# Moving the expert-row GELU, the weight product and the first 24 value-row sums ahead of the value phase, with a matching change to the row-fetch pacing

A Trainium2 kernel in raw Bass, reviewed for correctness before it was run.

## The reference

~~~python
import jax, jax.numpy as jnp
from jax import lax
import numpy as np
D_MODEL = 1024
BATCH = 1
SEQ = 512
DEPTH = 1
DEC_BATCH = 1
DEC_SEQ = 32
PAST_LEN = 512
CHUNK = 64
MIX_WIDTH = D_MODEL
WIDTH_A = MIX_WIDTH // 2
WIDTH_B = MIX_WIDTH - WIDTH_A
IN_COLS = 3 * WIDTH_A + 2 * WIDTH_B
CONV_A = 3
CONV_B = 31
N_KEYS = 128
N_EXPERTS = N_KEYS * N_KEYS
PEER_HEADS = 8
PEER_TOPK = 16
D_KEY = 128
PEER_BLOCK = 128
EPS = 1e-6
kernel_name = 'hymba_style_conv_hybrid_peer_stream_step'
def rmsnorm(x, g):
    xf = x.astype(jnp.float32)
    y = xf * lax.rsqrt(jnp.mean(xf * xf, axis=-1, keepdims=True) + EPS)
    return (y * g.astype(jnp.float32)).astype(x.dtype)
def layernorm(x, g, b):
    xf = x.astype(jnp.float32)
    mu = jnp.mean(xf, axis=-1, keepdims=True)
    xc = xf - mu
    y = xc * lax.rsqrt(jnp.mean(xc * xc, axis=-1, keepdims=True) + EPS)
    return (y * g.astype(jnp.float32) + b.astype(jnp.float32)).astype(x.dtype)
def causal_dwconv(hist, x, w):
    k = w.shape[0]
    xp = jnp.concatenate([hist.astype(x.dtype), x], axis=1)
    y = lax.conv_general_dilated(xp, w[:, None, :].astype(x.dtype), window_strides=(1,), padding='VALID',
                                 dimension_numbers=('NWC', 'WIO', 'NWC'), feature_group_count=x.shape[-1])
    return y, xp[:, -(k - 1):]
def token_mixers(xn, hist_a, hist_b, w_in, conv_a_w, conv_b_w, conv_b_b, conv_norm_g, conv_norm_b,
                 out_norm_a_g, out_norm_b_g, w_out):
    proj = jnp.einsum('bld,de->ble', xn, w_in)
    h_a, c_a, b_a, v_b, g_b = jnp.split(
        proj, [WIDTH_A, 2 * WIDTH_A, 3 * WIDTH_A, 3 * WIDTH_A + WIDTH_B], axis=-1)
    conv_out_a, new_a = causal_dwconv(hist_a, c_a * h_a, conv_a_w)
    y_a = rmsnorm(b_a * conv_out_a, out_norm_a_g)
    glu = v_b * jax.nn.sigmoid(g_b)
    conv_out_b, new_b = causal_dwconv(hist_b, glu, conv_b_w)
    z = jax.nn.silu(layernorm(conv_out_b + conv_b_b.astype(glu.dtype), conv_norm_g, conv_norm_b))
    y_b = rmsnorm(z, out_norm_b_g)
    y = jnp.einsum('ble,ed->bld', jnp.concatenate([y_a, y_b], axis=-1), w_out)
    return y, new_a, new_b
def peer_tokens(xt, w_q, sub_keys, u_experts, v_experts):
    q = jnp.einsum('td,de->te', xt, w_q).reshape(xt.shape[0], PEER_HEADS, 2, D_KEY)
    s = jnp.einsum('thpc,hpkc->thpk', q, sub_keys).astype(jnp.float32)
    s1, i1 = lax.top_k(s[:, :, 0], PEER_TOPK)
    s2, i2 = lax.top_k(s[:, :, 1], PEER_TOPK)
    cand = (s1[..., :, None] + s2[..., None, :]).reshape(xt.shape[0], PEER_HEADS, PEER_TOPK * PEER_TOPK)
    top_s, j = lax.top_k(cand, PEER_TOPK)
    e = (jnp.take_along_axis(i1, j // PEER_TOPK, axis=-1) * N_KEYS
         + jnp.take_along_axis(i2, j % PEER_TOPK, axis=-1))
    gate = jax.nn.softmax(top_s, axis=-1).astype(xt.dtype)
    u = jnp.take(u_experts, e, axis=0)
    v = jnp.take(v_experts, e, axis=0)
    act = jax.nn.gelu(jnp.einsum('td,thkd->thk', xt, u), approximate=False)
    return jnp.einsum('thk,thkd->td', gate * act, v)
def peer(xn, w_q, sub_keys, u_experts, v_experts):
    n, l, d = xn.shape
    t = n * l
    xt = xn.reshape(t, d)
    fn = lambda blk: peer_tokens(blk, w_q, sub_keys, u_experts, v_experts)
    if t % PEER_BLOCK == 0 and t > PEER_BLOCK:
        out = lax.map(fn, xt.reshape(t // PEER_BLOCK, PEER_BLOCK, d)).reshape(t, d)
    else:
        out = fn(xt)
    return out.reshape(n, l, d)
def trunk(x, hist_a, hist_b, norm_mix_g, w_in, conv_a_w, conv_b_w, conv_b_b, conv_norm_g, conv_norm_b,
          out_norm_a_g, out_norm_b_g, w_out, norm_ffn_g, w_q, sub_keys, u_experts, v_experts, final_norm_g):
    new_a, new_b = [], []
    for layer in range(DEPTH):
        y, ha, hb = token_mixers(rmsnorm(x, norm_mix_g[layer]), hist_a[layer], hist_b[layer], w_in[layer],
                                 conv_a_w[layer], conv_b_w[layer], conv_b_b[layer], conv_norm_g[layer],
                                 conv_norm_b[layer], out_norm_a_g[layer], out_norm_b_g[layer], w_out[layer])
        h = x + y
        x = h + peer(rmsnorm(h, norm_ffn_g[layer]), w_q[layer], sub_keys[layer], u_experts[layer], v_experts[layer])
        new_a.append(ha)
        new_b.append(hb)
    return rmsnorm(x, final_norm_g), jnp.stack(new_a), jnp.stack(new_b)
def setup_inputs(seed: int = 0) -> dict:
    key = jax.random.key(seed)
    ks = jax.random.split(key, 20)
    f32 = jnp.float32
    def nrm(k, shape, scale):
        return jax.random.normal(k, shape, f32) * scale
    def gain(k, shape):
        return 1.0 + 0.05 * jax.random.normal(k, shape, f32)
    return {
        'x_prompt': nrm(ks[0], (BATCH, SEQ, D_MODEL), 1.0),
        'x_sample': nrm(ks[1], (DEC_BATCH, DEC_SEQ, D_MODEL), 1.0),
        'cache_conv_a': nrm(ks[2], (DEPTH, DEC_BATCH, CONV_A - 1, WIDTH_A), 1.0),
        'cache_conv_b': nrm(ks[3], (DEPTH, DEC_BATCH, CONV_B - 1, WIDTH_B), 1.0),
        'norm_mix_g': gain(ks[4], (DEPTH, D_MODEL)),
        'w_in': nrm(ks[5], (DEPTH, D_MODEL, IN_COLS), D_MODEL ** -0.5),
        'conv_a_w': nrm(ks[6], (DEPTH, CONV_A, WIDTH_A), CONV_A ** -0.5),
        'conv_b_w': nrm(ks[7], (DEPTH, CONV_B, WIDTH_B), CONV_B ** -0.5),
        'conv_b_b': nrm(ks[8], (DEPTH, WIDTH_B), 0.02),
        'conv_norm_g': gain(ks[9], (DEPTH, WIDTH_B)),
        'conv_norm_b': nrm(ks[10], (DEPTH, WIDTH_B), 0.02),
        'out_norm_a_g': gain(ks[11], (DEPTH, WIDTH_A)),
        'out_norm_b_g': gain(ks[12], (DEPTH, WIDTH_B)),
        'w_out': nrm(ks[13], (DEPTH, MIX_WIDTH, D_MODEL), MIX_WIDTH ** -0.5),
        'norm_ffn_g': gain(ks[14], (DEPTH, D_MODEL)),
        'w_q': nrm(ks[15], (DEPTH, D_MODEL, PEER_HEADS * 2 * D_KEY), D_MODEL ** -0.5),
        'sub_keys': nrm(ks[16], (DEPTH, PEER_HEADS, 2, N_KEYS, D_KEY), D_KEY ** -0.5),
        'u_experts': nrm(ks[17], (DEPTH, N_EXPERTS, D_MODEL), D_MODEL ** -0.5),
        'v_experts': nrm(ks[18], (DEPTH, N_EXPERTS, D_MODEL), PEER_HEADS ** -0.5),
        'final_norm_g': gain(ks[19], (D_MODEL,)),
    }
def reference(x_prompt, x_sample, cache_conv_a, cache_conv_b, norm_mix_g, w_in, conv_a_w, conv_b_w, conv_b_b,
              conv_norm_g, conv_norm_b, out_norm_a_g, out_norm_b_g, w_out, norm_ffn_g, w_q, sub_keys,
              u_experts, v_experts, final_norm_g):
    zeros_a = jnp.zeros((DEPTH, x_prompt.shape[0], CONV_A - 1, WIDTH_A), x_prompt.dtype)
    zeros_b = jnp.zeros((DEPTH, x_prompt.shape[0], CONV_B - 1, WIDTH_B), x_prompt.dtype)
    y_prompt, conv_a_prompt, conv_b_prompt = trunk(
        x_prompt, zeros_a, zeros_b, norm_mix_g, w_in, conv_a_w, conv_b_w, conv_b_b, conv_norm_g, conv_norm_b,
        out_norm_a_g, out_norm_b_g, w_out, norm_ffn_g, w_q, sub_keys, u_experts, v_experts, final_norm_g)
    y_sample, conv_a_sample, conv_b_sample = trunk(
        x_sample, cache_conv_a, cache_conv_b, norm_mix_g, w_in, conv_a_w, conv_b_w, conv_b_b, conv_norm_g,
        conv_norm_b, out_norm_a_g, out_norm_b_g, w_out, norm_ffn_g, w_q, sub_keys, u_experts, v_experts,
        final_norm_g)
    return (y_prompt, y_sample, conv_a_prompt, conv_b_prompt, conv_a_sample, conv_b_sample)
_drawn_inputs = setup_inputs
def setup_inputs(seed=0):
    import zlib
    import numpy as np
    out = dict(_drawn_inputs(seed))
    spreads = {}
    factors = {'conv_norm_b': 3.316}
    for name, (base, spread) in spreads.items():
        noise = np.random.default_rng([zlib.crc32(name.encode()), seed]).standard_normal(out[name].shape)
        drawn = base * np.exp(spread * noise) if base else spread * noise
        out[name] = __import__('jax').numpy.asarray(drawn.astype(out[name].dtype))
    for name, factor in factors.items():
        out[name] = (out[name] * factor).astype(out[name].dtype)
    return out
~~~

## The kernel before

This version passed the check below.

Parts that the change does not touch are left out, as marked.

~~~python
from contextlib import ExitStack
import concourse.bass as bass
from concourse import mybir
F32 = mybir.dt.float32
F32R = mybir.dt.float32r
U32 = mybir.dt.uint32
I32 = mybir.dt.int32
F16 = mybir.dt.float16
ALU = mybir.AluOpType
ACT = mybir.ActivationFunctionType
AX_X = mybir.AxisListType.X
P = 128
D = 1024
KC = D // P
T_PROMPT, T_SAMPLE = 512, 32
T = T_PROMPT + T_SAMPLE
HALF = T // 2
WIDTH = 512
WC = WIDTH // P
TAPS_A, TAPS_B = 3, 31
HIST_A, HIST_B = TAPS_A - 1, TAPS_B - 1
PAD_A = 2 * HIST_A + T
PAD_B = 2 * HIST_B + T
HEADS, TOPK, NKEYS = 8, 16, 128
TILES = (T + P - 1) // P
EPS = 1e-6
POOL_Y = 3
Y_PIECES = ((POOL_Y, 5), (0, 2), (5, 7), (2, POOL_Y), (7, KC))
POOL_SQ = 3
SQ_X = KC - POOL_SQ
SQ_H = SQ_X + 3 * WC
SQ_Y = SQ_H + KC + 2
XQ = 4
RING = 4
N_IN, N_OUT, N_Q = 5 * WC, KC, 2 * HEADS
N_U = NKEYS
N_V = NKEYS
GROUP = 8
GROUPS = N_V // GROUP
QUARTER = 4
OUTPUTS = 2 * KC
FIRST_OUT = N_IN
FIRST_Q = FIRST_OUT + N_OUT
FIRST_U = FIRST_Q + N_Q
FIRST_V = FIRST_U + N_U
N_UNITS = FIRST_V + N_V
GATE_UP = 2.0 ** 14
GATHERED = 128
DENSE = T - GATHERED
DHALF = DENSE // 2
TILE_AT = tuple(t * P for t in range(TILES - 1)) + (DENSE,)
DTILES = TILES - 1
GT = 32
GTS = DENSE // GT
BATCH = 4
BATCHES = GT // BATCH
U_BEFORE = 14
U_AFTER = N_U // RING - U_BEFORE - GTS
LOW_LAP = FIRST_V // RING
SLOTS = HEADS * TOPK
ROWS_RING = 8
EARLY_HEADS = 1
DOTS_A_HEAD = 5
DOTS_A_GROUP = 6
DOTS_EARLY = (HEADS - EARLY_HEADS) * DOTS_A_HEAD
DOTS_BEFORE = DOTS_EARLY + GTS * DOTS_A_GROUP
FIRST_SUM, LAST_SUM = 3, N_V - 8
AHEAD = 3
def sums_until(v):
    return SLOTS * (min(max(v + 1, FIRST_SUM), LAST_SUM) - FIRST_SUM) // (LAST_SUM - FIRST_SUM)
def fetched_by(u):
    n = u - FIRST_U - 8
    if n < -2:
        return 0
    heads = DOTS_A_HEAD * max(7 * n // (RING * U_BEFORE - 6), 0)
    groups = DOTS_A_GROUP * max(u - FIRST_U - RING * U_BEFORE - 2, 0) // RING
    return min(min(heads, DOTS_EARLY) + groups, SLOTS) + ROWS_RING
PARAMS = {}
N_PARAMS = 0
for _name, _n in (("mix_g", KC), ("ffn_g", KC), ("final_g", KC), ("conv_a_w", WC * TAPS_A),
                  ("conv_b_w", WC * TAPS_B), ("conv_b_b", WC), ("conv_norm_g", WC), ("conv_norm_b", WC),
                  ("out_a_g", WC), ("out_b_g", WC), ("hist_a", WC * HIST_A), ("hist_b", WC * HIST_B)):
    PARAMS[_name] = N_PARAMS
    N_PARAMS += _n
CACHE_A = WC * 2 * HIST_A
N_CACHE = CACHE_A + WC * 2 * HIST_B
def build(nc, stream, x_t, params, sub_keys, u_rows, v_rows, final_g, y_t, y_rows, caches):
    gates_dram = nc.dram_tensor("gates_dram", (GTS, P, NKEYS, GT), F32, kind="Internal").ap()
    acts_dram = nc.dram_tensor("acts_dram", (N_U, P, DENSE), F32, kind="Internal").ap()
    with ExitStack() as ctx:
        def sb_in(stack, name, shape, dt=F32):
            return stack.enter_context(nc.sbuf_tensor(name, shape, dt))
        def sb(name, shape, dt=F32):
            return sb_in(ctx, name, shape, dt)
        def sem(name):
            return ctx.enter_context(nc.semaphore(name))
        par = sb("par", [P, N_PARAMS])
        hid = sb("hid", [P, KC, T])
        moving = ExitStack()
        mov_hi = sb_in(moving, "mov_hi", [P, KC, T], F32R)
        mov_lo = sb_in(moving, "mov_lo", [P, KC, T], F32R)
        moving.close()
        y_all = sb("y_all", [P, KC, T])
        sq_all = sb("sq_all", [P, KC, T])
        raw = sb("raw", [P, RING, KC * P])
        w_hi = sb("w_hi", [P, RING, KC * P], F32R)
        w_lo = sb("w_lo", [P, RING, KC * P], F32R)
        ones = sb("ones", [P, P])
        eps = sb("eps", [P, 1])
        iota_i = sb("iota_i", [P, P], I32)
        ident = sb("ident", [P, P])
        ident_half = sb("ident_half", [P, P], F16)
        twice_iota = sb("twice_iota", [P, P, 2], F16)
        std = sb("std", [P, T])
        rstd = sb("rstd", [P, T])
        cache_out = sb("cache_out", [P, N_CACHE])
        mixer = ExitStack()
        proj = sb_in(mixer, "proj", [P, N_IN, T])
        pad_a = sb_in(mixer, "pad_a", [P, WC, PAD_A])
        pad_b = sb_in(mixer, "pad_b", [P, WC, PAD_B])
        conv = sb_in(mixer, "conv", [P, PAD_B])
        nrm = sb_in(mixer, "nrm", [P, KC, T])
        sq = sb_in(mixer, "sq", [P, KC, T])
        mixer.close()
        act_ring = sb("act_ring", [P, 2, DENSE])
        gate = sb("gate", [P, TILES * HEADS, TOPK])
        sums = sb("sums", [P, D])
        queries = ExitStack()
        q_ring = sb_in(queries, "q_ring", [P, RING, T])
        keys = sb_in(queries, "keys", [P, 2 * HEADS, NKEYS])
        scores_g = sb_in(queries, "scores_g", [P, HEADS, 2 * NKEYS])
        x_rows_in = sb_in(queries, "x_rows_in", [P, D])
        queries.close()
        rows = sb("rows", [P, ROWS_RING, D])
        expert = sb("expert", [P, SLOTS], U32)
        dots = sb("dots", [P, SLOTS])
        gelu = sb("gelu", [P, SLOTS])
        weight = sb("weight", [P, SLOTS])
        row_sum = sb("row_sum", [P, 1])
        row_std = sb("row_std", [P, 1])
        row_rstd = sb("row_rstd", [P, 1])
        route = ExitStack()
        ij = sb_in(route, "ij", [P, 2, TILES, HEADS, TOPK], F16)
        gate_parts = sb_in(route, "gate_parts", [P, 2, DTILES, HEADS, TOPK], F16)
        tops = sb_in(route, "tops", [P, TILES * HEADS, TOPK])
        gate_sum = sb_in(route, "gate_sum", [P, TILES * HEADS])
        topk = ExitStack()
        scores = sb_in(topk, "scores", [P, HEADS, DTILES, 2 * NKEYS])
        pair = sb_in(topk, "pair", [P, DTILES, TOPK, TOPK])
        best = sb_in(topk, "best", [P, DTILES, 2, TOPK])
        best_at = sb_in(topk, "best_at", [P, DTILES, 2, TOPK], U32)
        placed = sb_in(topk, "placed", [P, DTILES, 2, TOPK])
        pair_at = sb_in(topk, "pair_at", [P, DTILES, TOPK], U32)
        topk.close()
        build_g = ExitStack()
# ... lines 156 to 163 left out
        acts_in = sb_in(values, "acts_in", [P, 2, QUARTER, DENSE])
        gates_in = sb_in(values, "gates_in", [P, 2, GTS, GROUP, GT])
        prod = sb_in(values, "prod", [P, 2, DENSE])
        prod_hi = sb_in(values, "prod_hi", [P, RING, DENSE], F32R)
# ... lines 168 to 171 left out
        ps_unit = ctx.enter_context(nc.psum_tensor("ps_unit", [P, 4, 512], F32))
        ps_misc = ctx.enter_context(nc.psum_tensor("ps_misc", [P, 4, 512], F32))
# ... lines 174 to 290 left out
        def _(sp):
# ... lines 292 to 312 left out
            with sp.Fori(1, first_load) as lap:
                for j in range(RING):
                    load(lap, j)
            sp.wait_ge(g_saved[0], 16 * ((GTS + 1) // 2))
            sp.wait_ge(g_saved[1], 16 * (GTS // 2))
            for s in range(2):
                load_gates(s, s)
# ... lines 320 to 346 left out
        def _(pool):
# ... lines 348 to 429 left out
            def fetch(n):
                table, s = (u_rows, v_rows)[n // SLOTS], n % SLOTS
                if n >= ROWS_RING:
                    pool.wait_ge(row_used, n - ROWS_RING + 1)
                nc.gpsimd.indirect_dma_start(
                    out=rows[:, n % ROWS_RING, :], out_offset=None, in_=table,
                    in_offset=bass.IndirectOffsetOnAxis(ap=expert[:, s:s + 1], axis=0),
                ).then_inc(row_in[n % ROWS_RING], 16)
            fetched = 0
            for u in range(FIRST_U, RING * LOW_LAP):
# ... lines 440 to 454 left out
        def _(pe):
            def unit(lap, j, hi, lo, chunk_ready=None):
                u = RING * lap + j
                pe.wait_ge(hi_made, u + 1)
# ... lines 459 to 468 left out
                last.then_inc(unit_done, 1)
            def channel_sum(src, ks, chunks, to, n_sq=None):
                for k in ks:
                    if n_sq is not None:
# ... lines 473 to 509 left out
            def out_unit(group, n):
# ... lines 511 to 515 left out
                for o in range(2):
# ... lines 517 to 519 left out
                    elif q > 3:
                        pe.wait_ge(dve_took, q - 3 if q < 6 else q - 1)
                    out = out_psum(q)
                    for k in range(WC):
# ... lines 524 to 526 left out
                        for m, (w, mov) in enumerate(((w_hi, mov_hi), (w_hi, mov_lo), (w_lo, mov_hi))):
                            for a in range(2):
                                at = (WC * o + k) * P
                                last = nc.tensor.matmul(out[:, a, :], w[:, j, at:at + P],
                                                        mov[:, WC * group + k, a * HALF:(a + 1) * HALF],
                                                        start=(k == 0 and m == 0), stop=(k == WC - 1 and m == 2))
                    last.then_inc(unit_done if o else out_half_done, 1)
            for c in range(WC):
                pe.wait_ge(conv_b_made, c + 1)
# ... lines 536 to 552 left out
            for a in range(2):
                for o in range(2):
                    if a == 0:
                        pe.wait_ge(dve_took, OUTPUTS - 3 + o)
                    for k in range(WC):
                        for m, (w, mov) in enumerate(((w_hi, mov_hi), (w_hi, mov_lo), (w_lo, mov_hi))):
                            at = (WC * o + k) * P
                            last = nc.tensor.matmul(unit_psum(o)[:, a, :], w[:, RING - 1, at:at + P],
                                                    half(mov[:, WC + k], a),
                                                    start=(k == 0 and m == 0), stop=(k == WC - 1 and m == 2))
                    last.then_inc(unit_done if a and o else late_out_done, 1)
            total(sq, 2, (sq_made, SQ_H + KC), 0, (0,))
            total(sq, 3, (sq_made, SQ_H + KC + 2), 0, (1,))
# ... lines 566 to 612 left out
            with pe.Fori(1, N_Q // RING) as lap:
                for j in range(RING):
# ... lines 615 to 618 left out
                    if j == 2:
                        head_scores(2 * lap, 0)
            def u_unit(lap, j):
                pe.wait_ge(act_took, N_IN + N_Q + RING * lap + j - 1)
                wait_split(pe, FIRST_U // RING + lap, j, False)
                for k in range(KC):
                    for n, (w, m) in enumerate(((w_hi, mov_hi), (w_hi, mov_lo), (w_lo, mov_hi))):
# ... lines 626 to 670 left out
            def value_chunk(k, j, out, part, first=False, last=False):
# ... lines 672 to 674 left out
                return ins
            def value_unit(lap, j, first=False, closing=None):
                value_ready(lap, j)
                for k in range(KC):
                    last = value_chunk(k, j, value_psum(k), slice(0, DENSE), first, last=(k == closing))
                last.then_inc(unit_done, 1)
            pe.wait_ge(act_took, N_IN + N_Q + N_U)
            pe.wait_ge(row_used, SLOTS)
            pe.wait_ge(g_took, BATCHES * GTS)
            for j in range(RING):
                value_unit(0, j, j == 0)
# ... lines 686 to 712 left out
        def _(act):
# ... lines 714 to 835 left out
            for j in range(RING):
                q_unit(0, j, split=j > 0)
                if j == 1:
                    for n, dst in enumerate((x_rows_in, sums)):
                        act.wait_ge(rows_turned, n + 1)
                        nc.scalar.activation(dst[:].rearrange("p (b n) -> p b n", b=2), ps_misc[:, 2 * n:2 * n + 2, :],
# ... lines 842 to 851 left out
            def spill(lap, j):
                act.wait_ge(act_took, N_IN + N_Q + RING * lap + j + 1)
                dst = acts_dram[bass.ds(RING * lap + j, 1)].rearrange("a p t -> p (a t)")
                act.dma_start(dst, act_ring[:, j % 2]).then_inc(act_saved[j], 16)
            def u_unit(lap, j, first=False, between=None):
                split_high(FIRST_U // RING + lap, j + 2)
                if not first:
                    act.wait_ge(act_saved[(j + 2) % RING], 16 * (lap + j // 2))
                if between:
                    between()
                act.wait_ge(unit_done, FIRST_U + RING * lap + j + 1)
                nc.scalar.activation(act_ring[:, j % 2], dense_psum(j), ACT.Gelu).then_inc(act_took, 1)
                spill(lap, j)
            for u in range(RING):
                u_unit(0, u, first=u < 2)
                if u == 0:
                    take_scores(HEADS - 1)
                    act.wait_ge(rows_in_made, 2)
                    act.wait_ge(scores_took, HEADS)
                    act.wait_ge(act_took, N_IN + N_Q)
                    nc.scalar.activation(x_rows, x_rows_in[:], ACT.Copy).then_inc(rows_placed, 1)
            def exponents(n, t0, t1):
                act.wait_ge(shifted, n + 1)
                nc.scalar.activation(gate[:, t0 * HEADS:t1 * HEADS], gate[:, t0 * HEADS:t1 * HEADS],
                                     ACT.Exp).then_inc(exp_made, 1)
            for lap in range(1, U_BEFORE - 1):
                for j in range(RING):
                    u_unit(lap, j)
                    if lap == 1 and j == 0:
                        exponents(0, DTILES, TILES)
            exponents(1, 0, DTILES)
            for j in range(RING):
                u_unit(U_BEFORE - 1, j)
            def take_gates(tg, s, b):
                act.wait_ge(g_done, BATCHES * tg + b + 1)
                nc.scalar.activation(gates[:, s, :, BATCH * b:BATCH * (b + 1)].rearrange("p i t -> p t i"),
                                     ps_misc[:, b % 2, :].rearrange("p (t i) -> p t i", t=BATCH),
                                     ACT.Copy, scale=1.0 / GATE_UP).then_inc(g_took, 1)
            def gate_group(tg):
                s = tg % 2
                for j in range(RING):
                    def between():
                        if j == 0 and tg > 1:
                            act.wait_ge(g_saved[s], 16 * (tg // 2))
                        take_gates(tg, s, 2 * j)
                        take_gates(tg, s, 2 * j + 1)
                    u_unit(U_BEFORE + tg, j, between=between)
                act.wait_ge(g_took, BATCHES * (tg + 1))
                act.dma_start(gates_dram[tg], gates[:, s]).then_inc(g_saved[s], 16)
            for tg in range(GTS):
                gate_group(tg)
            def product_high(v):
                act.wait_ge(prod_made, v + 1)
                if v >= RING:
                    act.wait_ge(unit_done, FIRST_V + v - RING + 1)
                nc.scalar.activation(prod_hi[:, v % RING], prod[:, v % 2], ACT.Copy).then_inc(prod_hi_made, 1)
            for lap in range(N_U // RING - U_AFTER, N_U // RING):
                for j in range(RING):
                    u_unit(lap, j)
                    if lap == N_U // RING - 1 and j < AHEAD:
                        product_high(j)
            act.wait_ge(unit_done, FIRST_V)
            for v in range(N_V):
                if v < N_V - 2:
                    split_high(FIRST_V // RING, v + 2)
                if v < N_V - AHEAD:
                    product_high(v + AHEAD)
                if v == 0:
                    act.wait_ge(row_used, SLOTS)
                    nc.scalar.activation(gelu[:], dots[:], ACT.Gelu).then_inc(gelu_made, 1)
                if v == LAST_SUM + 2:
                    act.wait_ge(row_sum_made, 1)
                    nc.scalar.activation(row_std[:], row_sum[:], ACT.Sqrt, bias=eps[:],
                                         scale=1.0 / D).then_inc(row_std_made, 1)
            for k in range(KC - 1):
                act.wait_ge(dve_took, OUTPUTS + k + 1)
                nc.scalar.activation(sq_f[:, k], hid[:, k, 0:DENSE], ACT.Square).then_inc(sq_made, 1)
                if k < POOL_Y:
                    nc.scalar.activation(y_sb[:, k], hid[:, k, 0:DENSE], ACT.Copy,
                                         scale=par_col("final_g", k)).then_inc(y_gained, 1)
            for a in range(2):
                act.wait_ge(late_took, a + 1)
                nc.scalar.activation(dhalf(sq_f[:, KC - 1], a), dhalf(hid[:, KC - 1], a), ACT.Square).then_inc(sq_made, 1)
                act.wait_ge(sum_done, 8 + a)
                nc.scalar.activation(dhalf(std[:], a), ps_unit[:, 2 + a, 0:DHALF], ACT.Sqrt, bias=eps[:],
                                     scale=1.0 / D).then_inc(std_made, 1)
            for a in range(2):
                for k0, k1 in Y_PIECES:
                    if k0 < POOL_Y:
                        act.wait_ge(y_made_pool, POOL_Y * a + k1)
                    else:
                        act.wait_ge(y_made, (KC - POOL_Y) * a + k1 - POOL_Y)
                    act.dma_start(y_t[:, k0:k1, a * DHALF:(a + 1) * DHALF],
                                  y_sb[:, k0:k1, a * DHALF:(a + 1) * DHALF]).then_inc(y_saved, 16)
        @block.vector
        def _(dve):
            count = {"n": 0, "loop": 0}
            def step(ins):
                ins.then_inc(dve_step, 1)
                count["n"] += 1
            def settle():
                dve.wait_ge(dve_step, count["n"] + count["loop"])
            def settle_for_max():
                settle()
                dve.sem_inc(dve_step, 1)
                count["n"] += 1
            def mov_low(n0, k, src, gain):
                dve.wait_ge(mov_hi_made, n0 + 1)
                nc.vector.scalar_tensor_tensor(out=mov_lo[:, k], in0=src, scalar=gain, in1=mov_hi[:, k].bitcast(F32),
                                               op0=ALU.mult, op1=ALU.subtract).then_inc(mov_lo_made, 1)
            def add_square(squares, k, n_sq=None):
                if n_sq:
                    dve.wait_ge(sq_made, n_sq)
                settle()
                ins = nc.vector.tensor_tensor(squares[:, 0], squares[:, 0], squares[:, k], ALU.add)
                if k == KC - 2:
                    ins.then_inc(sq_added, 1)
                else:
                    step(ins)
            def reciprocal(n, out):
# ... lines 972 to 984 left out
            for k in range(1, KC - 1):
                if k < SQ_X:
                    dve.wait_ge(sq_made, k + 1)
                else:
                    dve.wait_ge(x_sq_made, k + 1 - SQ_X)
                add_square(sq, k)
            reciprocal(1, rstd[:])
            dve.wait_ge(pads_ready, 1)
            def conv_b(c):
                n = HIST_B + T
                def tap(k, at=0, m=n):
                    return pad_b[:, c, at + k:at + k + m], par_col("conv_b_w", c * TAPS_B + k)
                sums = (conv[:, 0:n], odd_sum[:, 0:n])
                step(nc.vector.tensor_scalar(sums[0], *tap(0), par_col("conv_b_b", c), ALU.mult, ALU.add))
                step(nc.vector.tensor_scalar(sums[1], *tap(1), None, ALU.mult))
                for k in range(2, TAPS_B - 1):
                    x, w = tap(k)
                    dve.wait_ge(dve_step, count["n"] - 1)
                    step(nc.vector.scalar_tensor_tensor(out=sums[k % 2], in0=x, scalar=w, in1=sums[k % 2],
                                                        op0=ALU.mult, op1=ALU.add))
                settle()
                step(nc.vector.tensor_tensor(sums[0], sums[0], sums[1], ALU.add))
                settle()
                for at, to, m in ((0, 0, T_PROMPT), (T_PROMPT + HIST_B, T_PROMPT, T_SAMPLE)):
# ... lines 1009 to 1050 left out
            def add_output(q, factor):
# ... lines 1052 to 1056 left out
                k = q % KC
                nc.vector.tensor_tensor(halves(part[q % 2]), out_psum(q), halves(factor), ALU.mult).then_inc(dve_took, 1)
                dve.wait_ge(dve_took, q + 1)
                ins = nc.vector.tensor_tensor(hid[:, k], hid[:, k], part[q % 2], ALU.add)
# ... lines 1061 to 1067 left out
            for c in range(WC):
                nc.vector.tensor_tensor(proj[:, 2 * c], proj[:, 2 * c], rstd[:], ALU.mult).then_inc(scaled_b, 1)
            reciprocal(3, rstd_a)
            dve.wait_ge(rstd_made, 3)
# ... lines 1072 to 1106 left out
            for a in range(2):
# ... lines 1108 to 1110 left out
                for k in range(KC):
                    nc.vector.scalar_tensor_tensor(out=half(nrm[:, k], a), in0=half(hid[:, k], a),
                                                   scalar=par_col("ffn_g", k), in1=half(rstd[:], a),
                                                   op0=ALU.mult, op1=ALU.mult).then_inc(nrm_made, 1)
                    if k % 2:
                        dve.wait_ge(mov_hi_made, (2 + a) * KC + k)
# ... lines 1117 to 1126 left out
            LOWEST = -3.0e38
            def dot(n):
                dve.wait_ge(row_in[n % ROWS_RING], 16 * (n // ROWS_RING + 1))
                if n == 0:
                    dve.wait_ge(rows_placed, 1)
                nc.vector.tensor_tensor_reduce(out=rows[:, n % ROWS_RING, :], in0=rows[:, n % ROWS_RING, :], in1=x_rows,
                                               scale=1.0, scalar=0.0, op0=ALU.mult, op1=ALU.add,
                                               accum_out=dots[:, n:n + 1]).then_inc(row_used, 1)
            def add_row(s):
                n = SLOTS + s
                dve.wait_ge(row_in[n % ROWS_RING], 16 * (n // ROWS_RING + 1))
                dve.wait_ge(row_used, n)
                nc.vector.scalar_tensor_tensor(out=sums[:], in0=rows[:, n % ROWS_RING, :], scalar=weight[:, s:s + 1],
                                               in1=sums[:], op0=ALU.mult, op1=ALU.add).then_inc(row_used, 1)
            def best_pairs(head, source, t0, n_t, between=lambda at: None):
                tiles = range(n_t)
                rows_of = [(t, s) for t in tiles for s in range(2)]
# ... lines 1144 to 1210 left out
            def soften(n, t0, t1):
                part = gate[:, t0 * HEADS:t1 * HEADS]
                tops_of, sums_of = tops[:, t0 * HEADS:t1 * HEADS], gate_sum[:, t0 * HEADS:t1 * HEADS]
                rows_of = [P, (t1 - t0) * HEADS, TOPK]
                nc.vector.tensor_tensor(part, tops_of, tops_of[:, :, 0:1].broadcast_to(rows_of),
                                        ALU.subtract).then_inc(shifted, 1)
# ... lines 1217 to 1221 left out
                nc.vector.tensor_tensor(part, part, sums_of.unsqueeze(2).broadcast_to(rows_of),
                                        ALU.mult).then_inc(gate_made, 1)
            def dense_pairs(head, between=lambda at: None):
                dve.wait_ge(scores_took, head + 1)
                best_pairs(head, scores[:, head], 0, DTILES, between)
            dve.wait_ge(scores_g_took, 1)
            step(nc.vector.tensor_scalar(place, iota_i[:, 0:TOPK], 2.0 * NKEYS, None, ALU.mult))
            for head in range(HEADS):
                dve.wait_ge(scores_g_took, head + 1)
                best_pairs(head, scores_g[:, head:head + 1], DTILES, 1)
                if head == 3:
                    for early in range(EARLY_HEADS):
                        dense_pairs(early)
            nc.vector.scalar_tensor_tensor(
                out=expert[:], in0=ij[:, 0, DTILES].rearrange("p h k -> p (h k)"), scalar=float(NKEYS),
                in1=ij[:, 1, DTILES].rearrange("p h k -> p (h k)"), op0=ALU.mult, op1=ALU.add).then_inc(expert_made, 1)
            soften(0, DTILES, TILES)
            def dots_of(head, at):
                first = DOTS_A_HEAD * (head - EARLY_HEADS)
                for n in range(first + DOTS_A_HEAD * at // 3, first + DOTS_A_HEAD * (at + 1) // 3):
                    dot(n)
            for head in range(EARLY_HEADS, HEADS):
                dense_pairs(head, lambda at: dots_of(head, at))
            soften(1, 0, DTILES)
            dense_gate = gate[:, 0:DTILES * HEADS].rearrange("p (t h) k -> p t h k", h=HEADS)
            dve.wait_ge(gate_made, 2)
            step(nc.vector.tensor_scalar(gate_parts[:, 0], dense_gate, GATE_UP, None, ALU.mult))
            settle()
            nc.vector.scalar_tensor_tensor(out=gate_parts[:, 1], in0=dense_gate, scalar=GATE_UP, in1=gate_parts[:, 0],
                                           op0=ALU.mult, op1=ALU.subtract).then_inc(parts_made, 1)
            dve.wait_ge(turned, 4)
            def split_low(u):
                lap, j = u // RING, u % RING
                dve.wait_ge(raw_in[j], 16 * (lap + 1))
                dve.wait_ge(hi_made, u + 1)
                dve.wait_ge(unit_done, u - RING + 1)
                nc.vector.tensor_tensor(w_lo[:, j, :], raw[:, j, :], w_hi[:, j, :].bitcast(F32),
                                        ALU.subtract).then_inc(low_made, 1)
            def hot_batch(n):
                s = n % 2
                if n > 1:
                    dve.wait_ge(g_done, n - 1)
                hots = [P, BATCH // 2, P, 2]
                def by_token(m):
                    at = by_slot(m, BATCH * n, BATCH * (n + 1)).rearrange("p (g x) -> p g x", x=2)
                    return at.unsqueeze(2).broadcast_to(hots)
                keys_of = twice_iota[:].unsqueeze(1).broadcast_to(hots)
                step(nc.vector.tensor_tensor(hot_i[:, s], by_token(0), keys_of, ALU.is_equal))
                nc.vector.tensor_tensor(hot_j[:, s], by_token(1), keys_of, ALU.is_equal)
                settle()
                nc.vector.tensor_tensor(gated_hi[:, s], hot_i[:, s], by_token(2), ALU.mult)
                nc.vector.tensor_tensor(gated_lo[:, s], hot_i[:, s], by_token(3), ALU.mult).then_inc(hot_made, 1)
            done = [DOTS_EARLY]
            def dots_to(n):
                while done[0] < n:
                    dot(done[0])
                    done[0] += 1
            for tg in range(GTS):
                for b in range(BATCHES):
                    hot_batch(BATCHES * tg + b)
                    dots_to(min(DOTS_EARLY + DOTS_A_GROUP * tg + DOTS_A_GROUP * (b + 1) // BATCHES, SLOTS))
            def product(v):
                q, g = v // QUARTER, v // GROUP
                if v % QUARTER == 0:
                    dve.wait_ge(acts_back[q % 2], 16 * (q // 2 + 1))
                if v % GROUP == 0:
                    dve.wait_ge(gates_back[g % 2], 16 * (g // 2 + 1))
                if v > 1:
                    dve.wait_ge(prod_lo_made, v - 1)
                nc.vector.tensor_tensor(prod[:, v % 2].rearrange("p (g t) -> p g t", g=GTS),
                                        acts_in[:, q % 2, v % QUARTER].rearrange("p (g t) -> p g t", g=GTS),
                                        gates_in[:, g % 2, :, v % GROUP, :], ALU.mult).then_inc(prod_made, 1)
            def product_low(v):
                dve.wait_ge(prod_hi_made, v + 1)
                if v >= RING:
                    dve.wait_ge(unit_done, FIRST_V + v - RING + 1)
                nc.vector.tensor_tensor(prod_lo[:, v % RING], prod[:, v % 2], prod_hi[:, v % RING].bitcast(F32),
                                        ALU.subtract).then_inc(prod_lo_made, 1)
            dots_to(SLOTS)
            for v in range(AHEAD):
                product(v)
                if v:
                    product_low(v - 1)
            product_low(AHEAD - 1)
            split_low(FIRST_V)
            split_low(FIRST_V + 1)
            def split_next(u):
                if u + 2 < N_UNITS:
                    split_low(u + 2)
            summed = 0
            for v in range(N_V):
                if v < N_V - AHEAD:
                    product(v + AHEAD)
                if v == FIRST_SUM - 1:
                    dve.wait_ge(gelu_made, 1)
                    dve.wait_ge(gate_made, 2)
                    nc.vector.tensor_tensor(weight[:], gelu[:],
                                            gate[:, DTILES * HEADS:].rearrange("p h k -> p (h k)"),
                                            ALU.mult).then_inc(weight_made, 1)
                    dve.wait_ge(weight_made, 1)
                while summed < sums_until(v):
                    add_row(summed)
                    summed += 1
                split_next(FIRST_V + v)
                if v < N_V - AHEAD:
                    product_low(v + AHEAD)
                if v == LAST_SUM + 1:
                    dve.wait_ge(row_used, 2 * SLOTS)
                    nc.vector.tensor_tensor_reduce(out=rows[:, 0, :], in0=sums[:], in1=sums[:], scale=1.0, scalar=0.0,
                                                   op0=ALU.mult, op1=ALU.add, accum_out=row_sum[:]
                                                   ).then_inc(row_sum_made, 1)
                if v == LAST_SUM + 3:
                    dve.wait_ge(row_std_made, 1)
                    step(nc.vector.reciprocal(row_rstd[:], row_std[:]))
                    settle()
                    dve.wait_ge(gain_in, 16)
                    nc.vector.scalar_tensor_tensor(out=y_rows_sb, in0=sums[:].rearrange("p (k n) -> p k n", k=KC),
                                                   scalar=row_rstd[:], in1=gain_rows, op0=ALU.mult,
                                                   op1=ALU.mult).then_inc(y_rows_made, 1)
            def add_last_square(k):
                dve.wait_ge(sq_made, SQ_Y + k + 1)
                settle()
                ins = nc.vector.tensor_tensor(sq_f[:, 0], sq_f[:, 0], sq_f[:, k], ALU.add)
                if k == KC - 2:
                    ins.then_inc(sq_added, 1)
                else:
                    step(ins)
            dve.wait_ge(unit_done, N_UNITS - RING)
            step(nc.vector.tensor_tensor(hid[:, KC - 1, 0:DENSE], hid[:, KC - 1, 0:DENSE], value_psum(KC - 1), ALU.add))
            for k in range(KC - 1):
                dve.wait_ge(chunk_done, k + 1)
                nc.vector.tensor_tensor(hid[:, k, 0:DENSE], hid[:, k, 0:DENSE], value_psum(k),
                                        ALU.add).then_inc(dve_took, 1)
                if k > 1:
                    add_last_square(k - 1)
            add_last_square(KC - 2)
            settle()
            for a in range(2):
                dve.wait_ge(chunk_done, KC + a)
                nc.vector.tensor_tensor(dhalf(hid[:, KC - 1], a), dhalf(hid[:, KC - 1], a),
                                        ps_unit[:, a, 0:DHALF], ALU.add).then_inc(late_took, 1)
            dve.wait_ge(dve_took, OUTPUTS + KC - 1)
            dve.wait_ge(late_took, 2)
            for a in range(2):
                dve.wait_ge(std_made, 7 + a)
                nc.vector.reciprocal(dhalf(rstd[:], a), dhalf(std[:], a)).then_inc(rstd_made, 1)
                dve.wait_ge(rstd_made, 7 + a)
                for k in range(POOL_Y, KC):
                    nc.vector.scalar_tensor_tensor(out=dhalf(y_sb[:, k], a), in0=dhalf(hid[:, k], a),
                                                   scalar=par_col("final_g", k), in1=dhalf(rstd[:], a),
                                                   op0=ALU.mult, op1=ALU.mult).then_inc(y_made, 1)
def kernel(x_prompt, x_sample, cache_conv_a, cache_conv_b, norm_mix_g, w_in, conv_a_w, conv_b_w, conv_b_b,
           conv_norm_g, conv_norm_b, out_norm_a_g, out_norm_b_g, w_out, norm_ffn_g, w_q, sub_keys, u_experts,
# ... lines 1375 to 1378 left out
    def columns(w):
        w = np.asarray(w).reshape(KC, P, -1, P)
        return w.transpose(2, 1, 0, 3).reshape(-1, P, KC * P)
    def per_channel(a, chunks):
        a = np.asarray(a).reshape(chunks, P, -1)
        return a.transpose(1, 0, 2).reshape(P, -1)
    w_in_units = columns(w_in[0])
    order = [n * WC + c for c in range(WC) for n in (3, 4)] + [n * WC + c for c in range(WC) for n in (0, 1, 2)]
# ... lines 1387 to 1393 left out
    params = np.concatenate([
# ... lines 1395 to 1398 left out
        per_channel(np.asarray(cache_conv_a[0, 0]).T, WC), per_channel(np.asarray(cache_conv_b[0, 0]).T, WC)], axis=1)
    keys = np.ascontiguousarray(np.asarray(sub_keys[0]).transpose(3, 0, 1, 2).reshape(P, 2 * HEADS, NKEYS))
    gain_rows = np.ascontiguousarray(np.broadcast_to(np.asarray(final_norm_g), (P, D)))
    arrays = {"stream": stream, "x_t": x_t, "params": np.ascontiguousarray(params), "sub_keys": keys,
# ... lines 1403 to 1405 left out
    ins = [nc.dram_tensor(name, a.shape, mybir.dt.from_np(a.dtype), kind="ExternalInput").ap()
           for name, a in arrays.items()]
    y_t = nc.dram_tensor("y_t", (P, KC, DENSE), F32, kind="ExternalOutput").ap()
    y_rows = nc.dram_tensor("y_rows", (GATHERED, D), F32, kind="ExternalOutput").ap()
    caches = nc.dram_tensor("caches", (P, N_CACHE), F32, kind="ExternalOutput").ap()
# ... lines 1411 to 1419 left out
~~~

## The change

The weighted sum of gathered value rows used to begin only inside the value loop, where the vector engine is already busy with products and low splits. This version computes the GELU of the 128 row dots during a late lap of the U phase and forms the weights at once. It then adds the first 24 value rows before the first product. `fetched_by` lets Pool fetch those rows during the last U units, and `sums_until` spreads the remaining 104 rows over the value loop.

~~~diff
--- before.py
+++ after.py
@@ -64,18 +64,22 @@
 DOTS_A_GROUP = 6
 DOTS_EARLY = (HEADS - EARLY_HEADS) * DOTS_A_HEAD
 DOTS_BEFORE = DOTS_EARLY + GTS * DOTS_A_GROUP
 FIRST_SUM, LAST_SUM = 3, N_V - 8
+EARLY_SUMS = 24
+GELU_LAP = U_BEFORE + GTS + 1
 AHEAD = 3
 def sums_until(v):
-    return SLOTS * (min(max(v + 1, FIRST_SUM), LAST_SUM) - FIRST_SUM) // (LAST_SUM - FIRST_SUM)
+    n = min(max(v + 1, FIRST_SUM), LAST_SUM) - FIRST_SUM
+    return EARLY_SUMS + (SLOTS - EARLY_SUMS) * n // (LAST_SUM - FIRST_SUM)
 def fetched_by(u):
     n = u - FIRST_U - 8
     if n < -2:
         return 0
     heads = DOTS_A_HEAD * max(7 * n // (RING * U_BEFORE - 6), 0)
     groups = DOTS_A_GROUP * max(u - FIRST_U - RING * U_BEFORE - 2, 0) // RING
-    return min(min(heads, DOTS_EARLY) + groups, SLOTS) + ROWS_RING
+    sums = 3 * max(u - FIRST_U - RING * GELU_LAP - 2, 0) // 2
+    return min(min(heads, DOTS_EARLY) + groups, SLOTS) + ROWS_RING + min(sums, EARLY_SUMS)
 PARAMS = {}
 N_PARAMS = 0
 for _name, _n in (("mix_g", KC), ("ffn_g", KC), ("final_g", KC), ("conv_a_w", WC * TAPS_A),
                   ("conv_b_w", WC * TAPS_B), ("conv_b_b", WC), ("conv_norm_g", WC), ("conv_norm_b", WC),
@@ -904,22 +908,22 @@
                 act.wait_ge(prod_made, v + 1)
                 if v >= RING:
                     act.wait_ge(unit_done, FIRST_V + v - RING + 1)
                 nc.scalar.activation(prod_hi[:, v % RING], prod[:, v % 2], ACT.Copy).then_inc(prod_hi_made, 1)
+            def gelu_of_dots():
+                act.wait_ge(row_used, SLOTS)
+                nc.scalar.activation(gelu[:], dots[:], ACT.Gelu).then_inc(gelu_made, 1)
             for lap in range(N_U // RING - U_AFTER, N_U // RING):
                 for j in range(RING):
-                    u_unit(lap, j)
+                    u_unit(lap, j, between=gelu_of_dots if (lap, j) == (GELU_LAP, 0) else None)
                     if lap == N_U // RING - 1 and j < AHEAD:
                         product_high(j)
             act.wait_ge(unit_done, FIRST_V)
             for v in range(N_V):
                 if v < N_V - 2:
                     split_high(FIRST_V // RING, v + 2)
                 if v < N_V - AHEAD:
                     product_high(v + AHEAD)
-                if v == 0:
-                    act.wait_ge(row_used, SLOTS)
-                    nc.scalar.activation(gelu[:], dots[:], ACT.Gelu).then_inc(gelu_made, 1)
                 if v == LAST_SUM + 2:
                     act.wait_ge(row_sum_made, 1)
                     nc.scalar.activation(row_std[:], row_sum[:], ACT.Sqrt, bias=eps[:],
                                          scale=1.0 / D).then_inc(row_std_made, 1)
@@ -1297,8 +1301,15 @@
                     dve.wait_ge(unit_done, FIRST_V + v - RING + 1)
                 nc.vector.tensor_tensor(prod_lo[:, v % RING], prod[:, v % 2], prod_hi[:, v % RING].bitcast(F32),
                                         ALU.subtract).then_inc(prod_lo_made, 1)
             dots_to(SLOTS)
+            dve.wait_ge(gelu_made, 1)
+            dve.wait_ge(gate_made, 2)
+            nc.vector.tensor_tensor(weight[:], gelu[:], gate[:, DTILES * HEADS:].rearrange("p h k -> p (h k)"),
+                                    ALU.mult).then_inc(weight_made, 1)
+            dve.wait_ge(weight_made, 1)
+            for s in range(EARLY_SUMS):
+                add_row(s)
             for v in range(AHEAD):
                 product(v)
                 if v:
                     product_low(v - 1)
@@ -1307,19 +1318,12 @@
             split_low(FIRST_V + 1)
             def split_next(u):
                 if u + 2 < N_UNITS:
                     split_low(u + 2)
-            summed = 0
+            summed = EARLY_SUMS
             for v in range(N_V):
                 if v < N_V - AHEAD:
                     product(v + AHEAD)
-                if v == FIRST_SUM - 1:
-                    dve.wait_ge(gelu_made, 1)
-                    dve.wait_ge(gate_made, 2)
-                    nc.vector.tensor_tensor(weight[:], gelu[:],
-                                            gate[:, DTILES * HEADS:].rearrange("p h k -> p (h k)"),
-                                            ALU.mult).then_inc(weight_made, 1)
-                    dve.wait_ge(weight_made, 1)
                 while summed < sums_until(v):
                     add_row(summed)
                     summed += 1
                 split_next(FIRST_V + v)
~~~

## The check

The check is the build for the chip, then a run in the instruction-level simulator with its race detector on. The run must end, and the outputs must be finite and agree with the reference within bounds. The ways it can end:

A. it passes
B. a data race: two accesses to the same memory (SBUF, PSUM or DRAM) that nothing orders, a PSUM bank conflict among them
C. a semaphore race: a wait that different increments can meet, or an increment or clear that is not ordered with a wait and can change what the wait sees
D. deadlock or hang: instructions wait on each other for ever, whether the build finds the cycle, the simulator stops, or the run times out
E. NaN or inf turns up in an output or on the way
F. wrong values: finite, but they differ from the reference by more than the check allows
G. a read of memory that was never written or still holds another tile's data, or an access out of bounds
H. the build refuses the kernel: no space, an operand or instruction that the hardware rules do not allow, or a check of the builder such as low-precision accumulation
I. the chip stops the program with an error

## The review, before the run

**Constants.** `FIRST_U` = 44, `FIRST_V` = 172, `GTS` = 13 and `U_AFTER` = 5. `GELU_LAP` = 28, so the moved GELU sits in the ACT step for unit 156. Each engine runs its own in-order stream and meets the others only at semaphores (the Trainium skill, "Trainium Architecture — The Big Picture"). A new wait in the ACT stream therefore holds back everything ACT would do later.

**Riskiest: ACT's new wait against Pool's pacing.** `gelu_of_dots` waits for `row_used` >= 128. It runs as `between`, after `split_high(FIRST_U // RING + lap, j + 2)`. At lap 28, j = 0 that call splits unit 158, so `hi_made` stands at 159. Unit 159 is split only in the next `u_unit`, after the GELU.

The 128th dot needs row n = 127, which Pool fetches according to `fetched_by(u)`:
- u = 158: heads are capped at 35, groups = 6·56//4 = 84, plus 8, and sums = 0. That is 127 rows, n = 0..126.
- u = 159: groups = 6·57//4 = 85, giving 128, plus one early sum. Row 127 first appears here.

The outcome depends on the order inside Pool's loop body, which is not shown. If Pool makes the low part of unit u before it fetches, u = 159 starts with a wait for `hi_made` >= 160. ACT cannot supply that until `row_used` is 128. DVE stops in `dot(127)` on `row_in[7]`, having made 127 dots. That is a closed cycle: ACT waits on DVE, DVE on Pool and Pool on ACT.

If the fetch precedes the split, row 127 goes out and the chain clears with no margin.

The offsets favour split first. `u - FIRST_U - RING * U_BEFORE - 2` matches Pool at u to ACT at u − 2, and that ACT step is the one that makes high part u. The first fetches, at u = 50, line up the same way with ACT's `exponents(0, ...)` at unit 48. The old code had no such cycle, because its GELU stood at v = 0, after every U high split.

**Early sums, if that point clears.** `add_row(23)` needs row 151. At u = 169, sums = 3·11//2 = 16, so 128 + 8 + 16 = 152 rows are out. Low split 169 needs `hi_made` >= 170, which ACT reaches at unit 167. ACT first waits for a product after unit 168 (`product_high(0)`), so this part has no cycle. Fetching n = 151 needs `row_used` >= 144, or 16 sums, which are available.

**Row ring.** `fetch` waits for `row_used` >= n − 7. `add_row` waits for its own `row_in` count and for `row_used` >= n. Slot reuse and the serial adds into `sums` stay ordered.

**`sums` initial value.** ACT writes it before the `rows_in_made` >= 2 wait that precedes `rows_placed`. DVE waits for `rows_placed` at dot 0, so the earlier `add_row(0)` is still ordered after it.

**`gelu`, `weight`, `gate`.** DVE waits for `gelu_made` and `gate_made` >= 2, then for `weight_made`. With these waits no race appears.

**Counts.** `sums_until` gives 24 for v <= 2 and 128 from v = 119, so `row_used` reaches 256 before the reduction at v = 121. Pool leaves the U loop with 155 rows fetched. The remaining fetches should continue from `fetched`.

**Products.** `product`, `product_high` and `product_low` keep their order and counts and only start later.

**Numerics and table.** The row order and fp32 adds are unchanged. `Gelu` is already the function in use during the U phase. Shapes and dtypes are the same.

**Least trusted place:** the GELU wait at `(GELU_LAP, 0)` against `fetched_by(158)` = 127. One row is missing while ACT withholds the next high part. The unseen Pool order is the only escape.

Chances: A 0.36, B 0.02, C 0.01, D 0.57, E 0.01, F 0.01, G 0.01, H 0.01, I 0.00.

Forecast: D.

## The result

The version deadlocked.

~~~text
DeadlockException: Deadlock detected!
simulate(): machine quiescent with 9 timeline(s) still parked — deadlock:
  core 0 I-10262: parked on SemWait { wait: SyncWait { sync_type: semaphore, id: 182, ant_name: Some("row_in7"), wait_mode: sem_ge_imm, wait_value: Some(256), wait_reg: None }, receive_overhead_ns: 7 }
  core 0 I-10264: parked on DeviceAcquire { device: Engine { engine: DVE, component: WAIT_STAGE }, role: OTHER, parts: DeviceParts { mask: 65535, mode: 0 } }
  core 0 I-12127: parked on DeviceAcquire { device: Engine { engine: DVE, component: WAIT_STAGE }, role: OTHER, parts: DeviceParts { mask: 65535, mode: 0 } }
  core 0 I-129: parked on SemWait { wait: SyncWait { sync_type: semaphore, id: 110, ant_name: Some("hi_made"), wait_mode: sem_ge_imm, wait_value: Some(160), wait_reg: None }, receive_overhead_ns: 0 }
  core 0 I-1776: parked on SemWait { wait: SyncWait { sync_type: semaphore, id: 110, ant_name: Some("hi_made"), wait_mode: sem_ge_imm, wait_value: Some(160), wait_reg: None }, receive_overhead_ns: 8 }
  core 0 I-4721: parked on SemWait { wait: SyncWait { sync_type: semaphore, id: 114, ant_name: Some("act_took"), wait_mode: sem_ge_reg, wait_value: None, wait_reg: Some("PE_tmp_4717") }, receive_overhead_ns: 12 }
  core 0 I-6815: parked on SemWait { wait: SyncWait { sync_type: semaphore, id: 183, ant_name: Some("row_used"), wait_mode: sem_ge_imm, wait_value: Some(128), wait_reg: None }, receive_overhead_ns: 8 }
  core 0 I-6817: parked on DeviceAcquire { device: Engine { engine: Activation, component: WAIT_STAGE }, role: OTHER, parts: DeviceParts { mask: 65535, mode: 0 } }
  core 0 I-6819: parked on DeviceAcquire { device: Engine { engine: Activation, component: WAIT_STAGE }, role: OTHER, parts: DeviceParts { mask: 65535, mode: 0 } }
  Core 0: DVE waits for PL, PL waits for ACT, ACT waits for DVE.
  The program has branches, so an instruction said to be still to come may never run.
  Core 0: DVE is stuck at I-10262 (CustomDveAnt, kernel.py:1136): row_in7 (Sem182) is 240 and must be >= 256. PL I-1781 (DMACopy, kernel.py:438) would add 16, but comes 3 instructions after I-1776, where PL is stuck; 16 more instructions would add to it.
  Core 0: PL is stuck at I-1776 (EventSemaphore, just before kernel.py:364): hi_made (Sem110) is 159 and must be >= 160. ACT I-6822 (Activation, kernel.py:723) would add 1, but comes 4 instructions after I-6815, where ACT is stuck; 140 more instructions would add to it.
[cut]
~~~

## The repair

A later version passed the same check. Against the failing version:

~~~diff
--- before.py
+++ after.py
@@ -59,20 +59,20 @@
 LOW_LAP = FIRST_V // RING
 SLOTS = HEADS * TOPK
 ROWS_RING = 8
 EARLY_HEADS = 1
 DOTS_A_HEAD = 5
 DOTS_A_GROUP = 6
 DOTS_EARLY = (HEADS - EARLY_HEADS) * DOTS_A_HEAD
 DOTS_BEFORE = DOTS_EARLY + GTS * DOTS_A_GROUP
 FIRST_SUM, LAST_SUM = 3, N_V - 8
-EARLY_SUMS = 24
-GELU_LAP = U_BEFORE + GTS + 1
+EARLY_SUMS = 12
+GELU_LAP = U_BEFORE + GTS + 3
 AHEAD = 3
 def sums_until(v):
     n = min(max(v + 1, FIRST_SUM), LAST_SUM) - FIRST_SUM
     return EARLY_SUMS + (SLOTS - EARLY_SUMS) * n // (LAST_SUM - FIRST_SUM)
 def fetched_by(u):
     n = u - FIRST_U - 8
     if n < -2:
         return 0
     heads = DOTS_A_HEAD * max(7 * n // (RING * U_BEFORE - 6), 0)
~~~

## Why

**The fault.** The change moves ACT's wait for all 128 dots into the U phase. It comes before the ACT instruction that Pool needs in order to reach the last row those dots depend on.

**ACT.** `GELU_LAP` = 14 + 13 + 1 = 28, so the GELU runs in the step for unit 44 + 4·28 = 156. In code order that step:
- calls `split_high(FIRST_U // RING + lap, j + 2)`, which splits unit 4·39 + 2 = 158 and brings `hi_made` to 159;
- calls `between()`, which waits for `row_used` >= 128.

The split of unit 159 belongs to the next `u_unit` and stands behind that wait.

**Pool.** `fetched_by(158)` = 35 + 6·56//4 + 8 = 127, so rows 0 to 126 are out. `fetched_by(159)` first includes row 127. The Pool loop body is left out, but the tool settles its order. Pool is stuck at I-1776 on `hi_made` >= 160, and the `DMACopy` I-1781 "comes 3 instructions after I-1776". In iteration 159 the split's wait therefore precedes the fetch.

**DVE.** In `dots_to(SLOTS)`, `dot(127)` waits for `row_in[7]` >= 16·(127//8 + 1) = 256. Rows 7, 15, ..., 119 have made 15 arrivals, which is the 240 reported. `row_used` stays at 127.

So DVE waits for Pool's row 127, Pool waits for ACT's split of unit 159, and ACT waits for DVE's 128th dot. The message names that cycle. PE's parked `act_took` wait fits as a consequence, since ACT has stopped. The engine of I-129, also parked on `hi_made` >= 160, is not named.

The earlier version had the GELU at v == 0, after `act.wait_ge(unit_done, FIRST_V)`. Every U unit had been split by then.

**The repair.** `GELU_LAP = U_BEFORE + GTS + 3` = 30 breaks the cycle. The GELU now stands in the step for unit 164, after the split of unit 166, so `hi_made` can reach 167 first. Row 127 is still paced at u = 159, because the `groups` term does not use `GELU_LAP`. Pool can pass that iteration with seven units to spare. This removes the cyclic dependence itself, and the repaired version passed.

`EARLY_SUMS = 12` does not act on the reported cycle, but by counting, with this pacing formula, a cut to 14 or fewer must accompany the later lap. The same constant sits in `fetched_by`, where `sums` becomes 3·(u − 166)//2. ACT stops for `product_high(0)` after unit 168 with `hi_made` at 171, so Pool gets through u = 170 but not u = 171. By u = 170 there are 128 + 8 + 6 = 142 rows, enough for 14 early sums. All early sums precede `product(0)` on DVE. With 24, `add_row(14)` would need row 142, which first comes at u = 171, behind a split that waits on that product: a second deadlock (not run). With 12, the last row needed is 139, fetched at u = 169.

**Not settled.** No run changes only one of the two constants. By the count, moving the GELU alone to (28, 1) would also let Pool pass unit 159, and u = 170 would then offer 18 sums' worth of rows, enough for n = 151 (not run).

## On a chip

It would hang on a chip too: three in-order instruction streams each wait on a semaphore that only the next one can raise, and nothing in the cycle depends on timing. This rests on the code's order and on the Trainium skill's "Debugging Trainium Hangs", which lists an unsatisfiable set of semaphore waits as a cause of kernel hangs; no chip run is shown.

## The review in hindsight

The review forecast D and named the cycle that occurred: `hi_made` at 159, Pool needing 160, and `dot(127)` on `row_in[7]` with 127 dots made.

The deciding step was computing `fetched_by` on both sides of the point where ACT stops. 127 rows at u = 158 and 129 at u = 159 (128 plus one for the early sums) put the missing row just beyond what ACT had split.

The one unknown was whether Pool's loop splits or fetches first, and that code is left out. The review inferred split first from the pacing offsets, noting that Pool at u matches ACT at u − 2 and that the first fetches at u = 50 line up with ACT's unit 48. The tool output confirms that order, with the fetch three instructions after the stuck wait. Keeping 0.36 on a pass for the unseen order was fair.

Its check of the 24 early sums also holds for that version: row 151 comes at u = 169, before ACT's first wait for a product. No real flaw stands out.

## What to carry to other kernels

When a wait is moved earlier in one engine's stream, list what that engine produces after the wait, and check that nothing the wait depends on needs any of it, through every other engine. Evaluate pacing formulas at the exact iteration where the engine stops, since here one row out of 128 closed the cycle. Several constants may share one pacing budget: after moving one of them, recount every consumer against what the producer can reach before its next stop.
